# A change to a kernel

A Trainium2 kernel in Tile. Each change is traced through the code before it is run; then its result is given, and at the end why.

## The inputs

From the reference program:

~~~python
D_MODEL = 1024
BATCH = 1
SEQ = 512
DEPTH = 1
DEC_BATCH = 8
DEC_SEQ = 8
PAST_LEN = 4096
PAGE_SIZE = 128
SSM_INNER = D_MODEL
SSM_HEAD_DIM = 64
SSM_HEADS = SSM_INNER // SSM_HEAD_DIM
SSM_GROUPS = 2
SSM_STATE = 128
SSM_CONV = 4
SSM_CHUNK = 64
SSM_CONV_DIM = SSM_INNER + 2 * SSM_GROUPS * SSM_STATE
ML_HEADS = 4
ML_V_DIM = D_MODEL // ML_HEADS
ML_QK_DIM = ML_V_DIM // 2
ML_INNER = ML_HEADS * ML_V_DIM
ML_QK_WIDTH = ML_HEADS * ML_QK_DIM
ML_CHUNK = 64
MIX_WIDTH = SSM_INNER + ML_INNER
IN_WIDTH = SSM_INNER + SSM_CONV_DIM + SSM_HEADS + 2 * ML_QK_WIDTH + ML_INNER + 2 * ML_HEADS + ML_INNER
N_MEM = 256
X_HEADS = 4
X_HEAD_DIM = D_MODEL // X_HEADS
X_WIDTH = X_HEADS * X_HEAD_DIM
FFN_HIDDEN = ((8 * D_MODEL + 3 * 256 - 1) // (3 * 256)) * 256
EPS = 1e-6
kernel_name = 'hymba_ssd_mlstm_memxattn_step'
~~~

The reference program's inputs, by name, type and shape:

~~~text
x_prompt: float32 [1, 512, 1024]
x_sample: float32 [8, 8, 1024]
mem_prompt: float32 [1, 256, 1024]
state_ssm: float32 [1, 8, 16, 64, 128]
state_conv: float32 [1, 8, 3, 1536]
state_mlstm_c: float32 [1, 8, 4, 128, 256]
state_mlstm_n: float32 [1, 8, 4, 128]
state_mlstm_m: float32 [1, 8, 4]
cache_mem_k: float32 [1, 8, 256, 4, 256]
cache_mem_v: float32 [1, 8, 256, 4, 256]
g_pre_mix: float32 [1, 1024]
w_in: float32 [1, 1024, 5656]
conv_w: float32 [1, 4, 1536]
conv_b: float32 [1, 1536]
dt_bias: float32 [1, 16]
a_log: float32 [1, 16]
d_skip: float32 [1, 16]
g_ssm_out: float32 [1, 1024]
b_igate: float32 [1, 4]
b_fgate: float32 [1, 4]
g_mlstm_out: float32 [1, 1024]
w_out: float32 [1, 2048, 1024]
g_post_mix: float32 [1, 1024]
g_mem: float32 [1, 1024]
w_mem_k: float32 [1, 1024, 1024]
w_mem_v: float32 [1, 1024, 1024]
g_pre_x: float32 [1, 1024]
w_xq: float32 [1, 1024, 1024]
w_xo: float32 [1, 1024, 1024]
g_post_x: float32 [1, 1024]
g_pre_ffn: float32 [1, 1024]
w_gate: float32 [1, 1024, 2816]
w_up: float32 [1, 1024, 2816]
w_down: float32 [1, 2816, 1024]
g_post_ffn: float32 [1, 1024]
~~~

## The kernel

This version passes the check below. Parts that the changes do not touch are left out, as marked.

~~~python
from contextlib import ExitStack
import ml_dtypes
import numpy as np
import concourse.bacc as bacc
import concourse.bass as bass
import concourse.tile as tile
from concourse import mybir
from concourse.bass_utils import run_bass_kernel_spmd
F32 = mybir.dt.float32
F32R = mybir.dt.float32r
BF16 = mybir.dt.bfloat16
AF = mybir.ActivationFunctionType
# ... lines 13 to 15 left out
P = 128
# ... lines 17 to 94 left out
def build(nc, tc, ctx, I, O):
# ... lines 96 to 218 left out
    ml = stv.enter_context(tc.tile_pool(name="ml", bufs=1, reuse_waits="tile"))
# ... lines 220 to 224 left out
    expnm = ml.tile([P, 4, 4], F32, name="expnm")
# ... lines 226 to 437 left out
    with tc.high_priority(offset=1000):
# ... lines 439 to 462 left out
        A.activation(expnm, CT[:, 0:4, 100:104], AF.Exp, scale=-1.0)
# ... lines 464 to 601 left out
    ps = BP("ps_eg")
    TE.transpose(ps[:, 0:16], cdup.rearrange("p a t -> p (a t)"), ident[:16, :16])
    ecg = sd.tile([P, 8], F32, name="ecg")
    A.activation(ecg[0:64, :], ps[0:64, 0:8], AF.Exp)
    A.activation(ecg[64:128, :], ps[64:128, 8:16], AF.Exp)
    psh = BP("ps_hs")
    hbs = [stacks(sd, btk.rearrange("p g k -> p (g k)"), xes.rearrange("p h k -> p (h k)"), hb, 2) for hb in range(2)]
    for b in range(4):
        hns = [sd.tile([P, 16, 64], F32, name="h0", tag="t4", bufs=4) for _ in range(2)]
        for hb in range(2):
            S.dma_start(hns[hb], I["h0"][4 * hb + b])
        for g in range(2):
            for hb in (1, 0):
                q = 32 * (2 * g + hb)
                mm(psh[q:q + 32, :], cpad[:, g, 4 * hb + b, :],
                   hns[hb][:, 8 * g:8 * g + 8, :].rearrange("p h k -> p (h k)"),
                   start=b == 0, stop=b == 3, skip_group_check=True)
        for hb in range(2):
            bb, hn, (bst, xst) = 4 * hb + b, hns[hb], hbs[hb]
            bm = sd.tile([96, 256], F32R, name="bm", tag="bm", bufs=1)
            A.activation(bm, bst.bitcast(F32), AF.Copy, scale=C32("bmask")[:96, b:b + 1])
            G.tensor_tensor(hn, hn, decs[:, :, bb:bb + 1].to_broadcast([P, 16, 64]), op=ALU.mult)
            for g in range(2):
                ps = BP("ps_hu")
                mm(ps, bm[:, g * P:(g + 1) * P], xst[:, g * 512:(g + 1) * 512], start=True, stop=True)
                V.tensor_tensor(hn[:, 8 * g:8 * g + 8, :], hn[:, 8 * g:8 * g + 8, :],
                                ps.rearrange("p (h k) -> p h k", h=8), op=ALU.add)
            S.dma_start(O["ssms"][bb], hn.rearrange("p h k -> p (h k)"))
    yin = sd.tile([P, 8, 64], F32, name="yin", tag="ts", bufs=1)
    V.tensor_tensor(yin, psh.rearrange("p (h k) -> p h k", h=8), ecg.unsqueeze(2).to_broadcast([P, 8, 64]), op=ALU.mult)
    ps = BP("ps_yt")
    yf = yin.rearrange("p h k -> p (h k)")
    for j in range(4):
        TE.transpose(ps[:, j * P:(j + 1) * P], yf[:, j * P:(j + 1) * P], ident)
    V.tensor_tensor(y[:, :, TP:T].rearrange("p (g j) t -> p g j t", g=2), y[:, :, TP:T].rearrange("p (g j) t -> p g j t", g=2),
                    ps.rearrange("p (j g t) -> p g j t", g=2, t=TS), op=ALU.add)
    st2.close()
    st.close()
    stb.close()
    zp = stv.enter_context(tc.tile_pool(name="zp", bufs=1, reuse_waits="tile"))
    for j in range(1, 8):
        qk_tile(j)
    vt4 = vt4_[:, 0:4128].rearrange("p (c h k) -> p c h k", c=4, h=4)
    vt = [vt4[:, c, :, :] for c in range(4)] + [vts]
    for v_ in vt:
        G.memset(v_[:, :, 256:257], 1.0)
        G.memset(v_[:, :, 257:258], 0.0)
    def gemm_tok(src, xh_, xl_, chunks, evac, acc=False, units=None):
        units = units or [split_w(src[:, i, :], acc=acc) for i in range(2)]
        for c0 in range(0, len(chunks), 2):
            ps = GP("ps_v")
            for c, (t0, n) in enumerate(chunks[c0:c0 + 2]):
                if n == TS:
                    for k in range(KT):
                        hi, lo = units[k // 4]
                        j = (k % 4) * 256
                        mm(ps[:, 0:256], xh_(k, t0, P), hi[:, j:j + 256], start=k == 0, stop=k == KT - 1, skip_group_check=True)
                        mm(ps[:n, 0:256], xh_(k, t0, n), lo[:, j:j + 256], start=False, stop=k == KT - 1, skip_group_check=True)
                    break
                for k in range(KT):
                    hi, lo = units[k // 4]
                    j = (k % 4) * 256
                    ah, al = xh_(k, t0, n), xl_(k, t0, n)
                    o = ps[:n, c * 256:c * 256 + 256]
                    mm(o, ah, hi[:, j:j + 256], start=k == 0, stop=False, skip_group_check=True)
                    mm(o, al, hi[:, j:j + 256], start=False, stop=False, skip_group_check=True)
                    m = mm(o, ah, lo[:, j:j + 256], start=False, stop=k == KT - 1, skip_group_check=True)
            evac(c0, ps)
        return m
    def v_evac(h):
        def ev(c, ps):
            if c < 4:
                for i in range(2):
                    A.activation(vt4[:, c + i, h, 0:256], ps[:, 256 * i:256 * i + 256], AF.Copy, scale=rx[:, c + i:c + i + 1])
            else:
                A.copy(vts[:TS, h, 0:256], ps[TS:P, 0:256])
                V.tensor_tensor(vts[:TS, h, 0:256], vts[:TS, h, 0:256], ps[:TS, 0:256], op=ALU.add)
                A.activation(vts[:TS, h, 0:256], vts[:TS, h, 0:256], AF.Copy, scale=rx[:TS, 4:5])
        return ev
    for h in range(4):
# ... lines 682 to 690 stand in the diff
        den = num[:, :, 256:257].rearrange("p c o -> p (c o)")
        V.scalar_tensor_tensor(d, den, -1.0, den, op0=ALU.mult, op1=ALU.max)
        V.tensor_tensor(d, d, ex, op=ALU.max)
        V.reciprocal(d, d)
        v = pool.tile([P, n4], F32, name="hn_v", tag="hn_v", bufs=2)
        yy = pool.tile([P, n4], F32, name="hn_y", tag="hn_y", bufs=2)
        a = pool.tile([P, n4], F32, name="hn_a", tag="hn_a", bufs=2)
        V.tensor_tensor(v, d, d, op=ALU.mult)
        V.tensor_tensor(v, v, ss, op=ALU.mult)
        V.tensor_scalar(v, v, 1.0 / 256.0, EPS, op0=ALU.mult, op1=ALU.add)
        G.tensor_tensor(yy, v, C32("nhalf")[:, :n4], op=ALU.pow)
        V.tensor_tensor(a, yy, yy, op=ALU.mult)
        V.scalar_tensor_tensor(a, a, -0.5, v, op0=ALU.mult, op1=ALU.mult)
        V.scalar_tensor_tensor(a, a, 1.5, yy, op0=ALU.add, op1=ALU.mult)
        V.tensor_tensor(a, a, d, op=ALU.mult)
        return a
    for h in range(4):
        q, k = qk[:, h, :], qk[:, 4 + h, :]
        psb = MP("ps_d")
        mm(psb, sel[:68, h:h + 1].to_broadcast([68, P]), sxst[:, 0:TP], start=True, stop=True)
        qs = mp_.tile([P, 384], F32, name="qs", tag="qs", bufs=2)
        A.activation(qs, psb[:, P:TP], AF.Exp)
        G.tensor_tensor(qs, qs, q[:, P:TP], op=ALU.mult)
        dm = mp_.tile([P, 512], F32, name="dm", tag="dm", bufs=2)
        for c in range(4):
            V.scalar_tensor_tensor(dm[:, c * P:(c + 1) * P], psb[:, c * P:(c + 1) * P], CT[:, c, 64 + h:65 + h],
                                   C16("maskp"), op0=ALU.add, op1=ALU.add)
        A.activation(dm, dm, AF.Exp)
        pss = MP("ps_s")
        for c in range(4):
            mm(pss[:, c * P:(c + 1) * P], k[:, c * P:(c + 1) * P], q[:, c * P:(c + 1) * P], start=True, stop=True,
               skip_group_check=True)
        V.tensor_tensor(dm, dm, pss, op=ALU.mult)
        psk = MP("ps_k")
        for c in range(4):
            TE.transpose(psk[:, c * P:(c + 1) * P], k[:, c * P:(c + 1) * P], ident)
        kw = mp_.tile([P, 4, P], F32, name="kw", tag="kw", bufs=2)
        V.tensor_tensor(kw, psk.rearrange("p (c k) -> p c k", c=4), wendm[:, 0:4, h:h + 1].to_broadcast([P, 4, P]),
                        op=ALU.mult)
        num = mp_.tile([P, 4, 257], F32, name="num", tag="num", bufs=2)
        for c in range(4):
            psn = MP("ps_n")
            mm(psn[:, 0:257], dm[:, c * P:(c + 1) * P], vt[c][:, h, 0:257], start=True, stop=c == 0)
            if c:
                mm(psn[:, 0:257], qs[:, (c - 1) * P:c * P], cprev[:, 0:257], start=False, stop=True)
            V.tensor_copy(num[:, c, :], psn[:, 0:257])
            psc = MP("ps_c")
            mm(psc[:, 0:257], kw[:, c, :], vt[c][:, h, 0:257], start=True, stop=True)
            cn = mp_.tile([P, 258], F32, name="cst_", tag="cst_", bufs=4)
            if c == 0:
                A.copy(cn[:, 0:257], psc[:, 0:257])
            else:
# ... lines 743 to 749 stand in the diff
        for dv in range(2):
            pst = MP("ps_ht")
            for c in range(4):
                TE.transpose(pst[:, c * P:(c + 1) * P], num[:, c, dv * P:(dv + 1) * P], ident)
            A.copy(qk[:, 4 * dv + h, 0:TP], pst)
    st2 = ExitStack()
    ms = st2.enter_context(tc.tile_pool(name="mls", bufs=1, side="right", reuse_waits="tile"))
    psb = BP("ps_ds")
    pb3 = psb[:, 0:256].rearrange("p (h t) -> p h t", h=4)
    for h in range(4):
        mm(psb[:, h * TS:(h + 1) * TS], sel[:68, h:h + 1].to_broadcast([68, P]), sxst[:, TP:T], start=h == 0, stop=h == 3,
           skip_group_check=True)
    es = vt4_[:, 4128:4384].rearrange("p (h t) -> p h t", h=4)
    A.activation(es, pb3, AF.Exp)
    masks4 = C16("masks")[:TS, :].unsqueeze(1).to_broadcast([TS, 4, TS])
    ds_ = ms.tile([TS, 4, TS], F32, name="ds_")
    V.tensor_tensor(ds_, pb3[:TS], CT[:TS, 4, 64:68].unsqueeze(2).to_broadcast([TS, 4, TS]), op=ALU.add)
    G.tensor_tensor(ds_, ds_, masks4, op=ALU.add)
    A.activation(ds_, ds_, AF.Exp)
    pss = BP("ps_ss")
    for h in range(4):
        mm(pss[:TS, h * TS:(h + 1) * TS], qk[:, 4 + h, TP:T], qk[:, h, TP:T], start=True, stop=True, skip_group_check=True)
    V.tensor_tensor(ds_, ds_, pss[:TS, 0:256].rearrange("p (h t) -> p h t", h=4), op=ALU.mult)
    qpad = ms.tile([P, 4, NB, 32], F32, name="qpad")
    G.memset(qpad, 0.0)
    for b in range(NB):
        G.tensor_tensor(qpad[:, :, b, (b % 4) * 8:(b % 4) * 8 + 8], qk[:, 0:4, TP + 8 * b:TP + 8 * b + 8],
                        es[:, :, 8 * b:8 * b + 8], op=ALU.mult)
    psk = BP("ps_ks")
    for h in range(4):
        TE.transpose(psk[:TS, h * P:(h + 1) * P], qk[:, 4 + h, TP:T], ident)
    kws = ms.tile([TS, 4, P], F32, name="kws")
    V.tensor_tensor(kws, psk[:TS, :].rearrange("p (h k) -> p h k", h=4),
                    wendm[:TS, 4, :].unsqueeze(2).to_broadcast([TS, 4, P]), op=ALU.mult)
    for hb in range(2):
        r = slice(32 * hb, 32 * hb + 32)
        kst, vst = stacks(ms, kws.rearrange("p h k -> p (h k)"), vts.rearrange("p h k -> p (h k)"), hb)
        psn = BP("ps_nh")
        for h in range(4):
            mm(psn[32 * h:32 * h + 32, 0:257], ds_[r, h, r], vt[4][r, h, 0:257], start=True, stop=False,
               tile_position=(32 * hb, 32 * h), skip_group_check=True)
        for b in range(4):
            bb = 4 * hb + b
            c0 = ms.tile([P, 4, 258], F32, name="c0", tag="t4", bufs=4)
            S.dma_start(c0, I["c0"][bb])
            for h in range(4):
                mm(psn[32 * h:32 * h + 32, 0:257], qpad[:, h, bb, :], c0[:, h, 0:257], start=False, stop=b == 3,
                   skip_group_check=True)
            km = ms.tile([96, 512], F32R, name="km", tag="km", bufs=1)
            A.activation(km, kst.bitcast(F32), AF.Copy, scale=C32("bmask")[:96, b:b + 1])
            cn = c0
            for h in range(4):
                ps = BP("ps_cu")
                mm(ps[:, 0:258], km[:, h * P:(h + 1) * P], vst[:, h * 258:(h + 1) * 258], start=True, stop=True)
                V.scalar_tensor_tensor(cn[:, h, :], c0[:, h, :], es[:, h, 8 * bb + 7:8 * bb + 8], ps[:, 0:258],
                                       op0=ALU.mult, op1=ALU.add)
            S.dma_start(O["cs"][bb], cn)
        num = ms.tile([P, 1, 257], F32, name="nums", tag="nums", bufs=1)
        V.tensor_copy(num[:, 0, :], psn[:, 0:257])
        m4 = ms.tile([4, 4, 32], F32, name="m4t", tag="m4t", bufs=1)
        V.tensor_tensor(m4, C32("m4")[:4, :].rearrange("p (h t) -> p h t", h=4),
                        mrow[:, r].unsqueeze(1).to_broadcast([4, 4, 32]), op=ALU.mult)
        psx = BP("ps_mx")
# ... lines 813 to 820 stand in the diff
            TE.transpose(pst[:, dv * P:(dv + 1) * P], hn[:, dv * P:(dv + 1) * P], ident)
        A.copy(qk[:, :, TP + 32 * hb:TP + 32 * hb + 32], pst[:, 0:256].rearrange("p (d t) -> p d t", d=8))
    st2.close()
    st.close()
    def tmp():
        return zp.tile([P, 512], F32, name="tmp", tag="tmp", bufs=2)
    def z_evac(j):
        def ev(t0, n, ps):
            t = tmp()[:, 0:n]
            V.tensor_tensor(ps, ps, rxb[:, t0:t0 + n], op=ALU.mult)
            A.activation(t, ps, AF.Tanh, scale=0.5)
            V.scalar_tensor_tensor(t, t, 1.0, ps, op0=ALU.add, op1=ALU.mult)
            yj = y[:, j, t0:t0 + n]
            V.scalar_tensor_tensor(yj, t, 0.5, yj, op0=ALU.mult, op1=ALU.mult)
            add_sq(None, ssqg[j // 4], yj, j % 4, n, t0=t0, q=t)
        return ev
    ssqg = [zp.tile([P, 640], F32, name="ssqg%d" % g) for g in range(2)]
    for g in range(2):
        G.memset(ssqg[g][:, T:640], 1.0)
    for j in range(8):
        in_tile(21 + j, z_evac(j))
    big0 = ctx.enter_context(tc.tile_pool(name="big0", bufs=1, side="right", reuse_waits="tile"))
    def SL0(name, dt=F32R):
        return big0.tile([P, KT, T], dt, name=name, tag="s0", bufs=1)
    mixs_h = SL0("mixs_h")
    mixs_l = SL(2, "mixs_l", F32R)
    gn_rc = {}
    def gn_stats(g):
        gn_rc[g] = ssqg[g], rstd_cols([ssqg[g]], CHUNKS, "rg%d" % g, 512.0, GP)
    def gn_apply(g):
        rb, rc = gn_rc[g]
        rb = rb[:, 0:T]
        rstd_rows(rc, CHUNKS, rb, GP)
        for j in range(4 * g, 4 * g + 4):
            V.scalar_tensor_tensor(y[:, j, :], y[:, j, :], PAR("g_ssm", j), rb, op0=ALU.mult, op1=ALU.mult)
            split(mixs_h[:, j, :], mixs_l[:, j, :], y[:, j, :])
    mixm_h = SL(3, "mixm_h", F32R)
    mixm_l = SL(4, "mixm_l", F32R)
    ogs = zp.tile([P, KT, TS], F32, name="ogs")
    def og_evac(j):
        def ev(t0, n, ps):
            t = tmp()[:, 0:n]
            V.tensor_tensor(t, ps, rxb[:, t0:t0 + n], op=ALU.mult)
            A.activation(t, t, AF.Tanh, scale=0.5)
            hm = qk[:, 4 * (j % 2) + j // 2, t0:t0 + 256]
            V.scalar_tensor_tensor(hm, t[:, 0:256], 1.0, hm, op0=ALU.add, op1=ALU.mult)
            if t0:
                G.tensor_copy(ogs[:, j, :], t[:, 256:320])
        return ev
    GN = {0: lambda: gn_stats(0), 1: lambda: gn_stats(1), 2: lambda: gn_apply(0), 4: lambda: gn_apply(1)}
    for j in range(8):
        in_tile(29 + j, og_evac(j))
        if j in GN:
            GN[j]()
    for j in range(8):
        hm = qk[:, 4 * (j % 2) + j // 2, 0:TP]
        A.activation(mixm_h[:, j, 0:TP], hm, AF.Copy, scale=ghalf[:, j:j + 1])
        V.scalar_tensor_tensor(mixm_l[:, j, 0:TP], hm, ghalf[:, j:j + 1], mixm_h[:, j, 0:TP].bitcast(F32),
                               op0=ALU.mult, op1=ALU.subtract)
    o4 = ogs.rearrange("p (h d) t -> p h d t", d=2)
    for d in range(2):
        V.scalar_tensor_tensor(o4[:, :, d], o4[:, :, d], 1.0, qk[:, 4 * d:4 * d + 4, TP:T], op0=ALU.add, op1=ALU.mult)
    V.tensor_tensor(ogs, ogs, ghalf.unsqueeze(2).to_broadcast([P, KT, TS]), op=ALU.mult)
    split(mixm_h[:, :, TP:T], mixm_l[:, :, TP:T], ogs)
    stv.close()
    ph = ctx.enter_context(tc.tile_pool(name="rows", bufs=1, reuse_waits="tile"))
    spb.close()
    pn.append(ctx.enter_context(tc.tile_pool(name="pn", bufs=1, space=PSUM, reuse_waits="tile")))
    def ssq_tile(name):
        ssq = ph.tile([P, 640], F32, name=name, tag="ssq", bufs=2)
        G.memset(ssq[:, T:640], 1.0)
        return ssq
    def post_rstd(i, ssq, rb, name):
        return rstd_rows(rstd_cols([ssq], HCHUNKS[i], name, alloc=B0), HCHUNKS[i], rb, B0)
    def post_add(i, f, x, rb, js=range(8), pool=True):
        t0, n = HALVES[i]
        c = slice(t0, t0 + n)
        for j in js:
            e = G if pool and j % 3 == 1 else V
            e.tensor_tensor(f[:, j, c], f[:, j, c], rb[:, c], op=ALU.mult)
# ... lines 901 to 1340 left out
    def half_tile(*ms):
        p, n = ms[0][0], len(ms)
        for k in range(KT):
            for m, (_, u, j, i) in enumerate(ms):
# ... lines 1345 to 1705 left out
~~~

## The check

Each version is built for the chip and then run in the instruction-level simulator with its race detector on. The run must end, and the outputs must be finite and agree with the reference within bounds. A version can fail by a data race, a semaphore race, a deadlock, NaN or inf, wrong values, a read of memory that it has not written, or a refusal by the build. The simulator fills memory that was never written with NaN and refuses most reads of bytes that still belong to an earlier tile. Tile gives a tile its slot at its first write; tiles of one tag take their slots in the order in which the code first writes them, while other ready work may be reordered; a deadlock over slots is found when the kernel is built. The race detector takes semaphore waits and drains, with what follows from them, as order. Queue order serves between TensorE's matmuls and transposes, except in the row-tile case below; on another engine it does not order a compute instruction's write after an earlier compute instruction's read, whatever the distance. It also counts as data races, when nothing orders them, two engines on one PSUM bank and 32-partition quadrant, reads included; two matmuls from different row tiles of one tiling mode into one bank and quadrant; and two Pool instructions in which different Q7 cores both read or both write the same 16 partitions, the cores being counted from each operand's start partition. A wait on an engine's compute instruction covers its earlier compute instructions. Most reads of SBUF or PSUM bytes last written under another tensor's name are refused, padding included.

## Change 1, to the kernel above

~~~diff
--- before.py
+++ after.py
@@ -682,9 +682,8 @@
         gemm_tok(I["wv"][h], U, UL, CHUNKS, v_evac(h), True)
     st = ExitStack()
     mp_ = st.enter_context(tc.tile_pool(name="mlp", bufs=1, reuse_waits="tile"))
-    def head_norm(num, ex, n4, pool, name):
+    def head_norm(num, ex, n4, pool, jk):
         ss = pool.tile([P, n4], F32, name="hn_ss", tag="hn_ss", bufs=2)
-        jk = mp_.tile([P, 256], F32, name="hn_jk", tag="hn_jk", bufs=1)
         for c in range(n4):
             A.activation(jk, num[:, c, 0:256], AF.Square, accum_out=ss[:, c:c + 1])
         d = pool.tile([P, n4], F32, name="hn_d", tag="hn_d", bufs=2)
@@ -743,7 +742,8 @@
                 V.scalar_tensor_tensor(cn[:, 0:257], cprev[:, 0:257], scalem[:, c, h:h + 1], psc[:, 0:257],
                                        op0=ALU.mult, op1=ALU.add)
             cprev = cn
-        f = head_norm(num, expnm[:, :, h:h + 1].rearrange("p c o -> p (c o)"), 4, mp_, "p")
+        f = head_norm(num, expnm[:, :, h:h + 1].rearrange("p c o -> p (c o)"), 4, mp_,
+                      mp_.tile([P, 256], F32, name="hn_jk", tag="hn_jk", bufs=1))
         S.dma_start(O["cp"][:, h, :], cprev[:, 0:257])
         for c in range(4):
             V.tensor_scalar(num[:, c, 0:256], num[:, c, 0:256], f[:, c:c + 1], None, op0=ALU.mult)
@@ -813,8 +813,8 @@
         mm(psx[:, 0:1], m4.rearrange("p h t -> p (h t)"), ones[:4, :], start=True, stop=True)
         ex = ms.tile([P, 1], F32, name="exs", tag="exs", bufs=2)
         A.activation(ex, psx[:, 0:1], AF.Exp, scale=-1.0)
-        f = head_norm(num, ex, 1, ms, "s")
         hn = ms.tile([P, 256], F32, name="hns", tag="hns", bufs=1)
+        f = head_norm(num, ex, 1, ms, hn)
         V.tensor_scalar(hn, num[:, 0, 0:256], f, None, op0=ALU.mult)
         pst = BP("ps_hts")
         for dv in range(2):
~~~

### Trace

1. The hunks in order.
   - Hunk 1: `head_norm` loses the parameter `name` and takes `jk`. The allocation `jk = mp_.tile([P, 256], ..., tag="hn_jk", bufs=1)` leaves the body. The Square activation still writes `jk` in full, with `accum_out=ss[:, c:c + 1]`.
   - Hunk 2: the prompt call passes a fresh `mp_` tile, [P, 256] F32, tag `hn_jk`, bufs=1, made once per `h`.
   - Hunk 3: in the decode loop `hn` (pool `ms`, tag `hns`, bufs=1) is created before `head_norm` and passed as `jk`. The later `V.tensor_scalar(hn, num[:, 0, 0:256], f, ...)` writes it again.

2. Is `name` still used inside `head_norm`? The printed body uses the literals "hn_ss", "hn_d", "hn_v", "hn_y" and "hn_a". The hunk 1 context runs from `ss` to `d` and the rest of the body follows to `return a`; none of it reads `name`. Both call sites pass five arguments. No NameError arises.

3. Prompt call, h = 0, 1, 2, 3. The tile has the same pool, tag, shape and bufs as before, and its first write is still the c = 0 Square. The `tile()` call now runs before `ss` is allocated, but the slot is taken at the first write, which has not moved. For h = 1 the new `hn_jk` needs the h = 0 tile released; its accessors are four ScalarE activations, all traced by then. Each activation c = 0..3 overwrites the same 256 columns. This is ScalarE write after ScalarE write on one tile, tracked by Tile as WAW, as it was with one `jk` per call.

4. Decode call, hb = 0. Shapes: `jk` is `hn`, [P, 256] F32; the input `num[:, 0, 0:256]` is [P, 256]; n4 = 1 so there is one Square. ScalarE writes SBUF and accumulates into `ss[:, 0:1]`. The operands have the same kind as before and are legal.

5. Order of the two writes to `hn`: ScalarE writes squares, then VectorE writes `num * f`. Are they ordered? `hn` is one tile under one name, so Tile's access history records a WAW pair and makes the VectorE instruction wait. The data chain gives it too: `f` is `a`, from `d` and `v`, and `v` comes from `V.tensor_tensor(v, v, ss, op=ALU.mult)`, which reads the `ss` made by the very activation that writes `hn`. A wait on that activation's completion therefore precedes the scaling, through the GpSimd `pow` step and back to VectorE. The wait covers both outputs of the instruction.

6. Does the scaling read anything the Square destroyed? It reads `num[:, 0, 0:256]` and `f`; `num` (tag `nums`) is a different tile and the Square only reads it. Is `f` aliased with `hn`? `f` is the `hn_a` tile in `ms`, [P, 1], tag `hn_a`; the tag `hns` differs. The transposes `TE.transpose(pst[:, dv * P:...], hn[:, ...], ident)` for dv = 0, 1 come after the scaling, are RAW on it, and see all 256 columns rewritten. No squares are left over.

7. Slots of tag `hns`, bufs=1. hb = 0 first writes `hn` at the Square; readers end with two transposes. hb = 1's first write moves earlier in the code, from the scaling to the Square, and it needs hb = 0's `hn` released. Can this form a cycle? The release needs the hb = 0 Square, scaling and transposes, none of which depends on hb = 1 work: `pst` at hb = 0 is allocated before any hb = 1 tile, and its copy `A.copy(qk[..., TP + 32 * hb: ...], pst...)` follows in trace order. The hb = 1 Square is traced after them on ScalarE, so that queue does not hold the needed instructions behind it. `num` (`nums`, bufs=1) already makes hb = 1 wait for the hb = 0 scaling. No cycle.

8. Former link between pools: the decode call used to write `mp_`'s `hn_jk`. Now it does not, so `mp_`'s last use of that tag is the prompt h = 3. Since `st2.close()` and then `st.close()` still follow, the pool lifetime is unchanged. The h = 3 tile has accessors only on ScalarE; later tenants of those bytes wait for them.

9. Space: `hn_jk` keeps 1 KiB in `mp_`, and `hns` keeps 1 KiB in `ms`. Nothing grows. PSUM is untouched; GpSimd gets no new operand.

10. Weighing: the riskiest new access is the Square's write to `hn` against the later VectorE write and the previous iteration's transposes. The first closes through `ss` into `f`; the second through the `hns` slot wait. Values are identical to before, as the squares are scratch only. A pass is forecast.

Verdict before the run: it passes the check (chance of passing: 96 in 100).

### Result

The version passed the check. It also gave the right result on a Trainium2 chip.

## Why change 1 passed

A near version was refused by the build:

~~~text
ValueError: Not enough space for pool "mls" with 35.0625 kb per partition, max_allocated=0 in MemoryType.SB. There was 34.65625 kb per partition left
  Pool allocated at kernel.py:756
  line 1702, in kernel: with ExitStack() as ctx:
~~~

From that version to this one:

~~~diff
--- before.py
+++ after.py
@@ -683,7 +683,6 @@
     st = ExitStack()
     mp_ = st.enter_context(tc.tile_pool(name="mlp", bufs=1, reuse_waits="tile"))
-    def head_norm(num, ex, n4, pool, name):
+    def head_norm(num, ex, n4, pool, jk):
         ss = pool.tile([P, n4], F32, name="hn_ss", tag="hn_ss", bufs=2)
-        jk = pool.tile([P, 256], F32, name="hn_jk", tag="hn_jk", bufs=1)
         for c in range(n4):
             A.activation(jk, num[:, c, 0:256], AF.Square, accum_out=ss[:, c:c + 1])
@@ -744,5 +743,6 @@
                                        op0=ALU.mult, op1=ALU.add)
             cprev = cn
-        f = head_norm(num, expnm[:, :, h:h + 1].rearrange("p c o -> p (c o)"), 4, mp_, "p")
+        f = head_norm(num, expnm[:, :, h:h + 1].rearrange("p c o -> p (c o)"), 4, mp_,
+                      mp_.tile([P, 256], F32, name="hn_jk", tag="hn_jk", bufs=1))
         S.dma_start(O["cp"][:, h, :], cprev[:, 0:257])
         for c in range(4):
@@ -814,6 +814,6 @@
         ex = ms.tile([P, 1], F32, name="exs", tag="exs", bufs=2)
         A.activation(ex, psx[:, 0:1], AF.Exp, scale=-1.0)
-        f = head_norm(num, ex, 1, ms, "s")
         hn = ms.tile([P, 256], F32, name="hns", tag="hns", bufs=1)
+        f = head_norm(num, ex, 1, ms, hn)
         V.tensor_scalar(hn, num[:, 0, 0:256], f, None, op0=ALU.mult)
         pst = BP("ps_hts")
~~~

The tightest place is space in the pool `mls`. The near version allocated the scratch with `jk = pool.tile([P, 256], F32, name="hn_jk", tag="hn_jk", bufs=1)`, and the decode call passed `ms`. The tag `hn_jk` thus took 256 × 4 bytes = 1 KiB of `mls` beside `hns`. The message gives 35.0625 kb wanted and 34.65625 kb left, 0.40625 kb short.

Here the decode call passes `hn`, a tile the loop needs anyway: `f = head_norm(num, ex, 1, ms, hn)`. That leaves 34.0625 kb, 0.59375 kb inside the limit. The prompt call still takes `hn_jk` from `mp_`, as the near version's prompt call did, so the room left should be the same. The space rule comes from the message, the 1 KiB from the code.

The reuse of `hn` stays right because the Square's squares are scratch. `V.tensor_scalar(hn, num[:, 0, 0:256], f, None, op0=ALU.mult)` rewrites all 256 columns before the transposes read them. It needs `f`, which comes through `ss` from that same Square, and Tile records the write after write on `hn`.

The trace in hindsight. The forecast was right. Step 9 decides the space question: `hns` keeps 1 KiB in `ms` and no tag is added, which is what the near version broke. Steps 5 and 6 close the new sharing of `hn`, and step 7 the earlier first write under bufs=1. Recounted: both calls pass five arguments; [P, 256] F32 is 1 KiB; at n4 = 1 there is one Square, at n4 = 4 there are four. The result settles the doubts over slots and order on `hn`.

To carry over. When a helper's scratch tile moves between pools, add its bytes to the pool that now holds it; when it moves onto a caller's tile, check that the borrowed tile is wholly rewritten, after the scratch write, before any later real read.
